# A change to a kernel

A Trainium2 kernel in Tile. Each change is traced through the code before it is run; then its result is given, and at the end why.

## The inputs

From the reference program:

~~~python
D_MODEL = 1024
BATCH = 1
SEQ = 256
DEPTH = 2
PLE_DIM = 256
N_HEADS = 16
HEAD_DIM = 64
ATT_DIM = N_HEADS * HEAD_DIM
NSA_KV_HEADS = 4
NSA_KV_DIM = NSA_KV_HEADS * HEAD_DIM
CMP_BLOCK = 32
CMP_STRIDE = 16
CMP_HIDDEN = 256
SEL_BLOCK = 64
SEL_TOPN = 16
WINDOW = 512
NSA_Q_BLOCK = 64
NSA_PROJ = ATT_DIM + 6 * NSA_KV_DIM + 3 * N_HEADS
MOBA_KV_HEADS = 4
MOBA_KV_DIM = MOBA_KV_HEADS * HEAD_DIM
MOBA_BLOCK = 256
MOBA_TOPK = 3
MOBA_Q_BLOCK = 16
N_GROUPS = 4
EXPERTS_PER_GROUP = 8
N_EXPERTS = N_GROUPS * EXPERTS_PER_GROUP
TOPK_IN_GROUP = 2
D_EXPERT = 128
NORM_EPS = 1e-6
FORCED_SCORE = 1e9
DEPTH_2 = 4
N_MIXERS = 3
N_SUB = 3
D_FF = 2816
MACARON_W = 0.5
N_A = (DEPTH_2 + 2) // 3
N_B = (DEPTH_2 + 1) // 3
N_C = DEPTH_2 // 3
N_A_VRES = max(N_A - 1, 0)
RW_HEAD = 64
RW_HEADS = D_MODEL // RW_HEAD
RW_DECAY_LORA = max(32, int(round(1.8 * D_MODEL ** 0.5 / 32)) * 32)
RW_AAA_LORA = max(32, int(round(1.8 * D_MODEL ** 0.5 / 32)) * 32)
RW_GN_EPS = 64e-5
MB_GROUPS = 8
def setup_inputs(seed=0):
    out = dict(first_inputs(seed))
    for name, value in second_inputs(seed + 1).items():
        if name != "x":
            out[name + "_2"] = value
    return out
def setup_inputs(seed=0):
    import zlib
    import numpy as np
    out = dict(_drawn_inputs(seed))
    spreads = {}
    factors = {'a_ck_pos': 3.877,
     'k_norm_shared': 2.956,
     'b_q_norm': 2.739,
     'moe_b_expert': 2.916,
     'rw_w1_2': 8.0,
     'rw_w2_2': 8.0,
     'rw_a0_2': 8.0,
     'rw_k_k_2': 4.356,
     'rw_k_a_2': 4.149,
     'rw_ln_w_2': 7.653,
     'rw_ln_b_2': 8.0,
     'rw_v0_2': 8.0,
     'rw_v1_2': 3.424,
     'rw_v2_2': 3.397,
     'mb_conv_b_2': 8.0,
     'mb_D_2': 5.038,
     'mb_norm_g_2': 5.744,
     'sw_q_norm_2': 8.0,
     'sw_k_norm_2': 8.0,
     'sw_sinks_2': 200.0}
    for name, (base, spread) in spreads.items():
        noise = np.random.default_rng([zlib.crc32(name.encode()), seed]).standard_normal(out[name].shape)
        drawn = base * np.exp(spread * noise) if base else spread * noise
        out[name] = jnp.asarray(drawn.astype(out[name].dtype))
    for name, factor in factors.items():
        out[name] = (out[name] * factor).astype(out[name].dtype)
    return out
~~~

## The kernel

This version passes the check below. Parts that the changes do not touch are left out, as marked.

~~~python
import numpy as np
from contextlib import ExitStack
import concourse.bass as bass
import concourse.bacc as bacc
import concourse.tile as tile
from concourse import mybir
from concourse.bass_utils import run_bass_kernel_spmd
FT = mybir.dt.float32
I32 = mybir.dt.int32
FR = mybir.dt.float32r
AF = mybir.ActivationFunctionType
OP = mybir.AluOpType
AX = mybir.AxisListType
PSUM = bass.MemoryType.PSUM
DRAM = bass.MemoryType.DRAM
# ... lines 16 to 31 left out
def vec_layout():
# ... lines 33 to 50 left out
    for c in range(4):
        add(f"cw{c}", 32)
# ... lines 53 to 64 left out
def _vecs(x):
# ... lines 66 to 83 left out
    for c in range(4):
        put(f"cw{c}", _chunks(x["mb_conv_w_2"][0, c]))
# ... lines 86 to 210 left out
class Kern:
    def __init__(self, tc, A, out, ctx, nd=44, ns=10):
# ... lines 213 to 215 left out
        self.rawp = ep(name="rawp", bufs=3)
        self.hp = ep(name="hp", bufs=2)
        self.dp = ep(name="dp", bufs=nd)
        self.bp = ep(name="bp", bufs=3)
        self.tp = ep(name="tp", bufs=6)
        self.sp = ep(name="sp", bufs=ns)
        self.pp = ep(name="pp", bufs=3, space=PSUM)
        self.pt = ep(name="pt", bufs=2, space=PSUM)
        self.po = ep(name="po", bufs=2, space=PSUM)
        self.pss = ep(name="pss", bufs=1, space=PSUM)
# ... lines 226 to 237 left out
        self.identR = self.cp.tile([128, 128], FR, name="identR")
        nc.vector.tensor_copy(self.identR, self.ident)
        self.sumR = self.cp.tile([128, 32], FR, name="sumR")
# ... lines 241 to 249 left out
        self.pre, self.lpos, self.bpos, self.blag = [], 8, 2, 1
# ... lines 251 to 257 left out
        self.mod, self.after, self.nx = {}, [], []
# ... lines 259 to 263 left out
    def d(self, name, dt=FT):
        return self.dp.tile([128, 516], dt, name=name, tag="d")[:, :512]
    def t2(self, name, dt=FT):
        return self.tp.tile([128, 512], dt, name=name, tag="t2")
    def big(self, name):
        return self.bp.tile([128, 2048], FT, name=name, tag="big")
    def s(self, name, n=32):
        return self.sp.tile([128, 64], FT, name=name, tag="s")[:, :n]
    def ps(self, name="ps"):
        return self.pp.tile([128, 512], FT, name=name, tag="ps")
    def ptile(self, name="pt"):
        return self.pt.tile([128, 512], FT, name=name, tag="pt")
    def otile(self, name="po"):
        return self.po.tile([128, 512], FT, name=name, tag="po")
    def mm(self, out, lhsT, rhs, start=True, stop=True):
        self.nc.tensor.matmul(out, lhsT, rhs, start=start, stop=stop)
# ... lines 280 to 287 left out
        return self.rawp.tile([128, 2048], FT, name="raw", tag="raw")
    def wtile(self, ap, n, k):
        r = self.raw(ap, n)
        H = self.hp.tile([128, 2048], FR, name="wH", tag="wH")
        L = self.hp.tile([128, 2048], FR, name="wL", tag="wL")
        cuts = lambda c: [(a, min(n, a + c)) for a in range(0, n, c)]
        parts = lambda c: cuts((k + c - 1) // c * (n // k))
        for a, b in parts(self.cut):
            self.nc.scalar.activation(H[:, a:b], r[:, a:b], AF.Copy)
# ... lines 297 to 351 left out
    def fr_list(self, name, n):
        out = []
        for a in range(0, n, 2):
            h, l = self.d(name + "H", FR), self.d(name + "L", FR)
# ... lines 356 to 358 left out
    def split(self, dst, src):
        self.nc.scalar.activation(dst[0], src, AF.Copy)
        self.nc.vector.tensor_tensor(dst[1], src, dst[0], OP.subtract)
# ... lines 362 to 380 left out
            st = self.st = self.pss.tile([128, 512], FT, name="st", tag="st")
# ... lines 382 to 398 left out
    def setup(self):
        self.nx = self.after.pop(0)() if self.after else []
        self.XN = [[] for _ in self.nx]
        self.xt = [None for _ in self.nx]
    def scaled(self, k):
        nc = self.nc
        for n, (g, b) in enumerate(self.nx):
# ... lines 406 to 408 left out
            if k % 2 == 0:
                self.xt[n] = [self.dp.tile([128, 516], FR, name=m, tag="d") for m in ("xnH", "xnL")]
# ... lines 411 to 417 left out
            nc.scalar.activation(h[:, :256], self.X[:, k], AF.Copy, scale=g(k))
            nc.vector.scalar_tensor_tensor(l[:, :256], self.X[:, k], g(k), h[:, :256], op0=OP.mult, op1=OP.subtract)
            self.XN[n].append((h, l))
    def routed(self, k, g):
# ... lines 422 to 431 left out
        if k % 4 == 3:
            for q in range(2):
# ... lines 434 to 436 left out
                x = (self.d("xtH", FR), self.d("xtL", FR))
                self.split(x, px)
                self.XT.append(x)
    def norm_split(self, rb, g, b=None, name="n"):
        nc = self.nc
        out = self.fr_list(name, 8)
        for k in range(8):
            u = self.t2("u")[:, :256]
            nc.vector.scalar_tensor_tensor(u, self.X[:, k], g(k), rb, op0=OP.mult, op1=OP.mult)
            if b is None:
                self.split(out[k], u)
# ... lines 448 to 451 left out
    def out_proj(self, name, ap, X, gate=None, spare=0):
        nc = self.nc
        self.setup()
        for w in range(4):
# ... lines 456 to 459 left out
            for _ in range(spare if w < 3 else 0):
# ... lines 461 to 477 left out
    def q_proj(self, ap, X, rb=None, half=None):
        nc = self.nc
        Q, sel = [], self.load_sel(1)
# ... lines 481 to 492 left out
        def apply(h, r):
            for w in range(2):
# ... lines 495 to 497 left out
                nc.vector.tensor_tensor(Q[2 * h + w], p, Q[2 * h + w], OP.mult)
        W = self.wtile(ap[0], 2048, 8)
        for w in range(4):
# ... lines 501 to 511 left out
            q = self.d("Q")
            nc.vector.tensor_copy(q, p)
            Q.append(q)
# ... lines 515 to 519 left out
        return [Q[t // 2][:, (t % 2) * 256:(t % 2) * 256 + 256] for t in range(8)], lambda: apply(1, r)
# ... lines 521 to 531 left out
    def k_proj(self, ap, X, g, rs=None):
# ... lines 533 to 538 left out
        if rs is None:
            nc.scalar.activation(sq, p, AF.Square)
        else:
            for q in range(2):
                nc.scalar.activation(sq[:, q * 256:q * 256 + 256], p[:, q * 256:q * 256 + 256], AF.Square, scale=rs[:, q:q + 1])
# ... lines 544 to 547 left out
        if rs is not None:
            nc.vector.tensor_tensor(r.rearrange("p (q h) -> p q h", q=2), r.rearrange("p (q h) -> p q h", q=2),
                                    rs.unsqueeze(2).to_broadcast([128, 2, 4]), OP.mult)
# ... lines 551 to 570 left out
    def v_proj(self, ap, X, rs=None):
# ... lines 572 to 576 left out
        for q in range(2):
            self.nc.scalar.activation(v[:, q * 256:q * 256 + 256], p[:, q * 256:q * 256 + 256], AF.Copy, scale=1.0 if rs is None else rs[:, q:q + 1])
        return v.rearrange("p (q c) -> p q c", q=2)
    def pipe(self, units):
        live = []
        for u in units:
            live.append(u)
            live = [g for g in live if next(g, self) is not self]
            self.tick(self.arate)
        while live:
            live = [g for g in live if next(g, self) is not self]
    def attend(self, Q, branches, bias, sink=False, first=None):
# ... lines 589 to 591 left out
        def unit(t, q, bi):
# ... lines 593 to 596 left out
            self.mm(p[:, :, :nk], Q[t][:, q * 128:q * 128 + 128], K[pr][:, :, :nk])
            yield
# ... lines 599 to 609 left out
            yield
# ... lines 611 to 614 left out
            yield
# ... lines 616 to 629 left out
            yield
            P = self.d("PT")
            n = 2 * (q + 1) * 128
            nc.scalar.activation(P[:, :n], pt[:, :n], AF.Copy)
# ... lines 634 to 637 left out
            po = acc[t, q]
            for h in range(2):
                g = 2 * pr + h
                for kt in range(q + 1):
                    self.mm(po[h * 64:h * 64 + 64], V[:, kt, g * 64:g * 64 + 64],
                            P[:, (h * (q + 1) + kt) * 128:(h * (q + 1) + kt) * 128 + 128],
                            first is None and bi == 0 and kt == 0, bi == len(branches) - 1 and kt == q)
            if bi == len(branches) - 1:
                yield
                self.split((OUT[t][0][:, q * 128:q * 128 + 128], OUT[t][1][:, q * 128:q * 128 + 128]), po)
# ... lines 648 to 661 left out
    def compress(self, c, src, norm_g):
        nc = self.nc
        pos = self.v("pos" + c, 0, 32)
        blk = [self.d("blk") for _ in range(2)]
        for hi in range(2):
            for g in range(4):
                rows = slice((g % 2) * 64, (g % 2) * 64 + 64)
                tok = src[rows, (g // 2) * 256:(g // 2) * 256 + 256].rearrange("p (n r) -> p r n", r=16)
                for par in range(2):
                    o = blk[hi][par * 64:par * 64 + 64, :480].rearrange("p (l m) -> p l m", l=8)
                    nc.vector.tensor_tensor(o[:, :, g * 15:g * 15 + 15], tok[:, par::2, hi:hi + 15],
                                            pos[rows, 16 * hi + par:16 * hi + 16:2].unsqueeze(2).to_broadcast([64, 8, 15]), OP.add)
        yield
        p = self.ps()
        for hi in range(2):
            w1 = self.raw(self.A[f"c{c}1"][hi], 2048)
            for lc in range(8):
                self.mm(p[:60, :256], blk[hi][:, lc * 60:lc * 60 + 60], w1[:, lc * 256:lc * 256 + 256], hi + lc == 0, hi == 1 and lc == 7)
        hid = self.t2("hid")
        nc.scalar.activation(hid[:60, :256], p[:60, :256], AF.Gelu_apprx_tanh)
        yield
# ... lines 683 to 686 left out
        if c == "k":
# ... lines 688 to 690 left out
            yield
# ... lines 692 to 698 left out
            yield
# ... lines 700 to 712 left out
            yield out
# ... lines 714 to 719 left out
        for t2 in range(2):
# ... lines 721 to 723 left out
        yield
# ... lines 725 to 734 left out
        yield out
    def nsa(self):
        nc, A = self.nc, self.A
        X = self.XN[0]
        rs, rb = self.rstd_b(True)
# ... lines 740 to 751 left out
        next(ck)
        Ks = self.k_proj(A["nsa_kv"][2], X, self.gain("ak1", "aq"), rs)
        next(cv)
        next(ck)
        Vs = self.v_proj(A["nsa_kv"][3], X, rs)
        next(cv)
        next(ck)
        Ks = Ks()
        next(ck)
        next(cv)
# ... lines 762 to 771 left out
        KC, VCS = next(ck), next(cv)
        Q, rest = self.q_proj(A["nsa_q"], X, rb)
# ... lines 774 to 779 left out
        def compressed(h):
            for q in range(2):
                p = self.ps("sc")[:, :256]
                for t in range(4):
                    self.mm(p[:, t * 64:t * 64 + 64], Q[4 * h + t][:, q * 128:q * 128 + 128], KC[:, h * 64:h * 64 + 64])
                sc = self.t2("sc")[:, :256]
                v3 = sc.rearrange("p (s n) -> p s n", s=8)
                nc.vector.tensor_tensor(sc, p, cb[q][:, h * 256:h * 256 + 256], OP.add)
# ... lines 788 to 791 left out
                nc.scalar.activation(sc, sc, AF.Exp)
# ... lines 793 to 798 left out
                for b in range(2):
                    nc.tensor.transpose(pt[:, b * 128:b * 128 + 128], sc[:, b * 128:b * 128 + 128], self.ident)
                pc = self.d("PC")[:, :256]
                nc.scalar.activation(pc, pt[:, :256], AF.Copy)
                PC[h, q] = pc
        Kw = self.k_proj(A["nsa_kv"][4], X, self.gain("ak2", "aq"), rs)
        rest()
        compressed(0)
        Vw = self.v_proj(A["nsa_kv"][5], X, rs)
# ... lines 808 to 810 left out
        def first(po, t, q):
            o = (t // 4) * 256 + (t % 2) * 128
            self.mm(po, VCS[:, o:o + 128], PC[t // 4, q][:, (t // 2 % 2) * 128:(t // 2 % 2) * 128 + 128], True, False)
        gate = lambda b: (lambda t, q: G[q][:, b * 16 + 2 * t:b * 16 + 2 * t + 2])
        O = self.attend(Q, [(Ks, Vs, gate(1)), (Kw, Vw, gate(2))], bias, first=first)
        self.moe_pre(0)
        self.out_proj("nsa_o", A["nsa_o"], O, spare=2)
    def moba(self):
        A = self.A
        Xk, X = self.XN
        rs, rb = self.rstd_b(True)
        Q, rest = self.q_proj(A["mo_q"], X, rb)
        K = self.k_proj(A["mo_kv"][0], Xk, self.gain("ks", "bq"), rs)
        rest()
        V = self.v_proj(A["mo_kv"][1], Xk, rs)
        bias = self.load_alibi()
        K = K()
        O = self.attend(Q, [(K, V, None)], bias)
        self.moe_pre(1)
        self.out_proj("mo_o", A["mo_o"], O, spare=2)
    def swa(self, i):
        A = self.A
        X = self.adaln(i, 1)
        Q, rest = self.q_proj(A["swq"], X)
# ... lines 835 to 840 left out
        O = self.attend(Q, [(K, V, None)], lambda t, h: m, sink=True)
        self.out_proj("swo", A["swo"], O, self.gate(i, 1))
    def mraw(self, n, ap):
        kinds = ("raw", "wH", "wL", "raw", "wH", "wL", "raw", "big", "big", "big", "d", "d", "d")
        k = kinds[n] if n < 13 else kinds[(n - 14) % 13]
        if k == "d":
            t = [self.d("mp") for _ in range(4)]
# ... lines 848 to 854 left out
    def moe_loads(self, i):
        A = self.A
        return [A["mgu"][i, 4 * Q + e] if e < 4 else A["mdn"][i, 4 * Q + 2 * e - 8:4 * Q + 2 * e - 6].rearrange("e p c -> p e c")
                for Q in range(8) for e in range(6)]
    def moe_pre(self, i):
        self.pre = [None] * 10
        for ap in self.moe_loads(i)[10:14]:
            t = [self.d("mp") for _ in range(4)]
# ... lines 863 to 865 left out
    def moe(self, i):
# ... lines 867 to 875 left out
        lg = self.t2("lg")
        nc.vector.tensor_copy(lg[:36, :256], self.rt[:36, :256])
        pt = self.ptile()
        for q in range(2):
            nc.tensor.transpose(pt[:, q * 64:q * 64 + 36], lg[:36, q * 128:q * 128 + 128], self.ident[:36, :36])
        XT = self.XT
        Xt = lambda q, k, s: XT[2 * (k // 4) + q][s][:, (k % 4) * 128:(k % 4) * 128 + 128]
        z = self.d("route")
        at = lambda o, n: z[:, o:o + 2 * n].rearrange("p (q n) -> p q n", q=2)
        bc = lambda t, n: t.to_broadcast([128, 2, n])
        l3, e4, pen = at(0, 36), at(72, 4), at(80, 4)
        gm, gs, t0, m1, m2, w1, w2 = (at(88 + 2 * c, 1) for c in range(7))
        el, o1, o2, tmp, cw, rs = (at(112 + 64 * c, 32) for c in range(6))
        tt, red = nc.vector.tensor_tensor, nc.vector.tensor_reduce
        c2 = lambda n, k: self.cc(n)[:, :k].unsqueeze(1).to_broadcast([128, 2, k])
        for q in range(2):
            nc.vector.scalar_tensor_tensor(l3[:, q], pt[:, q * 64:q * 64 + 36], r[:, q:q + 1], self.v(f"rb{i}", 0, 36), op0=OP.mult, op1=OP.add)
        g4 = l3[:, :, 0:4]
        red(gm[:, :, 0], g4, AX.X, OP.max)
        tt(e4, g4, bc(gm, 4), OP.subtract)
        nc.scalar.activation(e4, e4, AF.Exp)
        red(gs[:, :, 0], e4, AX.X, OP.add)
        tt(pen, g4, bc(gm, 4), OP.is_equal)
        tt(pen, pen, c2("w32", 4), OP.mult)
        red(t0[:, :, 0], pen, AX.X, OP.max)
        tt(pen, pen, bc(t0, 4), OP.is_equal)
        nc.vector.tensor_scalar(pen, pen, -1.0, 1e30, op0=OP.add, op1=OP.mult)
        for q in range(2):
            tt(el[:, q].rearrange("p (g e) -> p g e", g=4), l3[:, q, 4:36].rearrange("p (g e) -> p g e", g=4),
               pen[:, q].unsqueeze(2).to_broadcast([128, 4, 8]), OP.add)
        for mx, o in ((m1, o1), (m2, o2)):
            red(mx[:, :, 0], el, AX.X, OP.max)
            tt(o, el, bc(mx, 32), OP.is_equal)
            tt(o, o, c2("w32", 32), OP.mult)
            red(t0[:, :, 0], o, AX.X, OP.max)
            tt(o, o, bc(t0, 32), OP.is_equal)
            if o is o1:
                nc.vector.scalar_tensor_tensor(el, o, -2e30, el, op0=OP.mult, op1=OP.add)
        tt(w2, m2, m1, OP.subtract)
        nc.scalar.activation(w2, w2, AF.Exp)
        nc.scalar.activation(self.junk, w2[:, 0], AF.Silu)
        asg = tmp
        tt(asg, o1, o2, OP.add)
        pr = self.ptile("rank")
        on = self.ones[:, 0:1].to_broadcast([128, 128])
        self.mm(pr[:, 0:64], self.cc("ls"), tmp.rearrange("p q n -> p (q n)"), True, False)
        self.mm(pr[:, 32:64], on, asg[:, 0], False, True)
        nc.vector.scalar_tensor_tensor(w1, w2, 1.0, gs, op0=OP.add, op1=OP.mult)
        nc.vector.reciprocal(w1, w1)
        tt(w2, w2, w1, OP.mult)
        tt(rs, pr[:, 0:64].rearrange("p (q n) -> p q n", q=2), asg, OP.mult)
        tt(o1, o1, bc(w1, 32), OP.mult)
        tt(o2, o2, bc(w2, 32), OP.mult)
        tt(cw, o1, o2, OP.add)
        i32 = self.cc("i32")
        G = [None] * 4
        for h in range(2):
            for q in range(2):
                g = G[2 * q + h] = self.d("G", FR)
                tt(g.rearrange("p (e s) -> p e s", e=16), rs[:, q, 16 * h:16 * h + 16].unsqueeze(2).to_broadcast([128, 16, 32]),
                   i32.unsqueeze(1).to_broadcast([128, 16, 32]), OP.is_equal)
        Gh = lambda q, e0, n: G[2 * q + e0 // 16][:, (e0 % 16) * 32:(e0 % 16) * 32 + 32 * n]
        RC = self.d("RC", FR)[:, :160].rearrange("p (q m c) -> p q m c", q=2, m=8)
        for q in range(2):
            nc.vector.tensor_scalar(o1[:, q], cw[:, q], r[:, q:q + 1], None, op0=OP.mult)
            for s, c in ((r[:, q:q + 1].to_broadcast([128, 8]), slice(0, 2)), (o1[:, q].rearrange("p (m e) -> p m e", m=8), slice(2, 10))):
                h, l = RC[:, q, :, c.start:c.stop:2], RC[:, q, :, c.start + 1:c.stop:2]
                if c.start == 0:
                    h, l = h[:, :, 0], l[:, :, 0]
                nc.scalar.activation(h, s, AF.Copy)
                tt(l, s, h, OP.subtract)
        SC, XG, YS = {}, {}, []
        def gather(b):
            for k in range(8):
                px = self.ps("xg")[:, :256]
                for q in range(2):
                    self.mm(px, Xt(q, k, 0), Gh(q, 8 * b, 8), q == 0, False)
                    self.mm(px, Xt(q, k, 1), Gh(q, 8 * b, 8), False, q == 1)
                if k % 2 == 0:
                    x = self.d("XG")
# ... lines 956 to 961 stand in the diff
            for c in range(2):
                for q in range(2):
                    self.mm(pc[:, 10 * c:10 * c + 10], Gh(q, 8 * b + 4 * c, 4), RC[:, q, 2 * b + c], q == 0, q == 1)
            t = self.s("SC", 24)
            nc.vector.tensor_copy(t[:, 4:24], pc[:, :20])
            c = t[:, 0:4].rearrange("p (m c) -> p m c", m=2)
            pc = t[:, 4:24].rearrange("p (m c) -> p m c", m=2)
            tt(c[:, :, 0], pc[:, :, 0], pc[:, :, 1], OP.add)
            for e in range(4):
                rows = slice(32 * e, 32 * e + 32)
                tt(c[rows, :, 1], pc[rows, :, 2 + 2 * e], pc[rows, :, 3 + 2 * e], OP.add)
            SC[b] = c
        def experts(Q):
            Wg, Wd = WT[6 * Q:6 * Q + 4], WT[6 * Q + 4:6 * Q + 6]
            pe = self.ps("pe")
            sl = lambda e: slice((Q % 2) * 128 + e * 32, (Q % 2) * 128 + e * 32 + 32)
            for k in range(8):
                for e in range(4):
                    wg = Wg[e][k // 2][:, (k % 2) * 256:(k % 2) * 256 + 256] if type(Wg[e]) is list else Wg[e][:, k * 256:k * 256 + 256]
                    self.mm(pe[32 * e:32 * e + 32, :256], XG[k, Q // 2][:, sl(e)], wg, k == 0, k == 7)
            t = self.t2("eh")
            c = SC[Q // 2][:, Q % 2]
            nc.scalar.activation(t[:, :128], pe[:, :128], AF.Silu, scale=c[:, 0:1])
            nc.vector.scalar_tensor_tensor(t[:, :128], pe[:, 128:256], c[:, 1:2], t[:, :128], op0=OP.mult, op1=OP.mult)
            pt = self.ptile("hT")
            nc.tensor.transpose(pt[:, :128], t[:, :128], self.ident)
            nc.vector.tensor_copy(t[:, 128:256], pt[:, :128])
            ys = []
            for h in range(2):
                pd = self.ps("pd")
                for e in range(4):
                    wd = Wd[e // 2]
                    self.mm(pd[32 * e:32 * e + 32], t[:, 128 + 32 * e:160 + 32 * e],
                            wd[(e % 2) * 2 + h] if type(wd) is list else wd[:, (e % 2) * 1024 + h * 512:(e % 2) * 1024 + h * 512 + 512])
                yy = (self.d("ysH", FR), self.d("ysL", FR))
                self.split(yy, pd)
                ys.append(yy)
            YS.append(ys)
        def scatter(Q):
            pt = self.ptile("gt")
            for c in range(2):
                for q in range(2):
                    self.mm(pt[:, c * 256 + q * 128:c * 256 + q * 128 + 128], Gh(q, 4 * Q + 4 * c, 4), self.identR)
            gt = self.d("GT", FR)
            nc.scalar.activation(gt, pt, AF.Copy)
            self.spare = Q == 6
# ... lines 1008 to 1013 stand in the diff
                    o = po[:, m * 256:m * 256 + 256]
                    for c in range(2):
                        y_ = YS[Q + c][k // 4]
                        g = gt[:, c * 256:c * 256 + 256]
                        self.mm(o, y_[0][:, (k % 4) * 128:(k % 4) * 128 + 128], g, c == 0, False)
                        self.mm(o, y_[1][:, (k % 4) * 128:(k % 4) * 128 + 128], g, False, c == 1)
                if Q < 6:
                    x2 = self.X[:, 2 * w:2 * w + 2].rearrange("p a b -> p (a b)")
                    tt(x2, po, x2, OP.add)
                else:
                    for m in range(2):
                        self.resid(2 * w + m, po[:, m * 256:m * 256 + 256])
        def plan():
            y, z = self.s("more", 64), self.s("more", 64)
            cnt, xb, cum, idx, off = y[:, 0:32], y[:, 32:64], z[:, 0:32], z[:, 32:48], z[:, 48:64]
            T = self.t2("T").rearrange("p (b e) -> p b e", b=16)
            pk = self.ptile("count")
            self.mm(pk[:, 0:64], on, tmp.rearrange("p q n -> p (q n)"))
            nc.vector.tensor_copy(xb, pk[:, 32:64])
            tt(cnt, pk[:, 0:32], xb, OP.add)
            nc.vector.tensor_scalar(xb, cnt, 32.0, None, op0=OP.is_gt)
            for k in range(2, 8):
                nc.vector.scalar_tensor_tensor(xb, cnt, 32.0 * k, xb, op0=OP.is_gt, op1=OP.add)
            nc.vector.tensor_tensor_scan(cum, self.zero[:, 0:1].to_broadcast([128, 32]), xb, 0.0, OP.add, OP.add)
            tt(T, cum.unsqueeze(1).to_broadcast([128, 16, 32]), self.cc("i32")[:, :16].unsqueeze(2).to_broadcast([128, 16, 32]), OP.is_lt)
            red(idx, T, AX.X, OP.add)
            nc.vector.tensor_scalar(idx, idx, 31.0, None, op0=OP.min)
            tt(T, T, xb.unsqueeze(1).to_broadcast([128, 16, 32]), OP.mult)
            red(off, T, AX.X, OP.add)
            tt(off, self.cc("i32")[:, :16], off, OP.subtract)
            nc.vector.tensor_scalar(off, off, 32.0, None, op0=OP.mult)
            tt(cum[:, 0:1], cum[:, 31:32], self.ones[:, 0:1], OP.subtract)
            nc.vector.tensor_scalar(cum[:, 0:1], cum[:, 0:1], 0.0, None, op0=OP.max)
            ii = self.sp.tile([128, 64], I32, name="ii", tag="s")
            nc.vector.tensor_copy(ii[:, 0:16], idx)
            nc.vector.tensor_copy(ii[:, 16:17], cum[:, 0:1])
            return ii, off
        def load(ii):
            e = nc.values_load(ii, min_val=0, max_val=31, engines=[mybir.EngineType.SP, mybir.EngineType.DVE])
            wg, wd = [self.d("lw") for _ in range(4)], [self.d("lw") for _ in range(2)]
            for k in range(4):
                nc.sync.dma_start(wg[k], A["mgu"][i, bass.ds(e, 1), :, k * 512:k * 512 + 512].rearrange("o p c -> (o p) c"))
            for k in range(2):
                nc.sync.dma_start(wd[k], A["mdn"][i, bass.ds(e, 1), :, k * 512:k * 512 + 512].rearrange("o p c -> (o p) c"))
            return e, wg, wd
# ... lines 1059 to 1071 stand in the diff
            if Q == 0:
                ii, off = plan()
            if Q == 1:
                self.P = self.fr_list("p", 2)
                for k in range(2):
# ... lines 1077 to 1090 stand in the diff
        s = self.s("ls", 8)
        for q in range(2):
            nc.vector.tensor_tensor(s[:, q:q + 1], rs[:, q, bass.ds(e, 1)], off, OP.subtract)
            nc.vector.tensor_tensor(s[:, 2 + 2 * q:3 + 2 * q], cw[:, q, bass.ds(e, 1)], rt[:, q:q + 1], OP.mult)
            nc.vector.tensor_copy(s[:, 3 + 2 * q:4 + 2 * q], rt[:, q:q + 1])
        gf, gr = self.t2("lgf")[:, :64], self.t2("lgr", FR)[:, :64]
        for q in range(2):
            for g in (gf, gr):
                nc.vector.tensor_scalar(g[:, q * 32:q * 32 + 32], self.cc("i32"), s[:, q:q + 1], None, op0=OP.is_equal)
        px = self.ps("lx")
        for k in range(8):
            for q in range(2):
                for h in range(2):
                    self.mm(px[:, k * 32:k * 32 + 32], Xt(q, k, h), gr[:, q * 32:q * 32 + 32], q + h == 0, q + h == 2)
        xg = self.t2("lxg")
        nc.vector.tensor_copy(xg[:, :256], px[:, :256])
# ... lines 1107 to 1114 stand in the diff
                k = 2 * g + c
# ... lines 1116 to 1121 stand in the diff
        for q in range(2):
            self.mm(pc[:32, 0:2], gf[:, q * 32:q * 32 + 32], s[:, 2 + 2 * q:4 + 2 * q], q == 0, q == 1)
        nc.vector.tensor_copy(s[:32, 6:8], pc[:32, 0:2])
# ... lines 1125 to 1130 stand in the diff
        ys = []
# ... lines 1132 to 1145 stand in the diff
        nc, A = self.nc, self.A
        X, rb = self.XN[0], self.rstd_b()
        P = self.P
        self.setup()
        Wp = self.wtile(A["pp"][i], 2048, 8)
        for w in range(4):
            W = self.wtile(A["pg"][i, w], 2048, 8)
            pg, pj = self.ps("pg"), self.otile("pj")
            Wq = (Wp[0][:, 2 * w:2 * w + 2], Wp[1][:, 2 * w:2 * w + 2])
            for m in range(2):
                self.mm3(pg[:, m * 256:m * 256 + 256], W, m * 128, m * 128 + 128, X)
                self.mm3(pj[:, m * 256:m * 256 + 256], Wq, m * 128, m * 128 + 128, P)
            sg = self.t2("sg")
            nc.vector.tensor_tensor(sg.rearrange("p (m c) -> p m c", m=2), pg.rearrange("p (m c) -> p m c", m=2),
                                    rb.unsqueeze(1).to_broadcast([128, 2, 256]), OP.mult)
            nc.scalar.activation(sg, sg, AF.Sigmoid)
            nc.vector.tensor_tensor(sg, pj, sg, OP.mult)
            for m in range(2):
                self.resid(2 * w + m, sg[:, m * 256:m * 256 + 256])
    def ada_start(self):
        nc, A = self.nc, self.A
        c = self.s("c", 8)
        nc.scalar.dma_start(c, A["c"])
        nc.scalar.activation(c, c, AF.Silu)
        self.cb = self.cp.tile([128, D], FT, name="cb")
        for h in range(2):
            p = self.otile("cb")
            for k in range(4):
                self.mm(p[:, k * 128:k * 128 + 128], c[:, 4 * h + k:4 * h + k + 1].to_broadcast([128, 128]), self.ident)
            nc.vector.tensor_copy(self.cb[:, h * 512:h * 512 + 512], p)
        self.raws = {}
    def ada_queue(self, i):
        self.raws[i] = self.cp.tile([128, 2, 72], FT, name=f"modr{i}", tag="modr", bufs=2)
        self.mod[i] = self.cp.tile([128, 72], FT, name=f"mod{i}")
        self.nc.sync.dma_start(self.mod[i], self.A["adab"][i])
        self.bg += [(i, b) for b in range(36)]
    def ada_load(self):
        if self.bg:
            i, b = self.bg.pop(0)
            w = self.buffer() if self.rate else self.big("raw")
            self.nc.sync.dma_start(w, self.A["adaw"][i, b])
            self.ready.append((i, b, w))
    def ada_run(self):
        if not self.ready and self.spare:
            self.ada_load()
        if self.ready:
            i, b, w = self.ready.pop(0)
            self.since = 0
            for h in range(2):
                for m in range(2):
                    wm = w[:, m * D + h * 512:m * D + h * 512 + 512]
                    self.nc.vector.tensor_tensor_reduce(wm, wm, self.cb[:, h * 512:h * 512 + 512], 1.0, 0.0, OP.mult, OP.add,
                                                        self.raws[i][:, h, 2 * b + m:2 * b + m + 1])
    def ada_done(self, i, s):
        nc = self.nc
        while any(u[0] == i and u[1] < 12 * s + 12 for u in self.ready + self.bg):
            self.ada_run()
        m = self.mod[i][:, s * 24:s * 24 + 24]
        for h in range(2):
            nc.vector.tensor_tensor(m, m, self.raws[i][:, h, s * 24:s * 24 + 24], OP.add)
        nc.vector.scalar_tensor_tensor(m[:, 8:16], m[:, 8:16], 1.0, self.v(f"ng{i}{s}", 0, 8), op0=OP.add, op1=OP.mult)
        if s != 1:
            nc.vector.tensor_scalar(m[:, 16:24], m[:, 16:24], 0.5, None, op0=OP.mult)
    def shift(self, i, s):
        return lambda k: self.mod[i][:, s * 24 + k:s * 24 + k + 1]
    def scale(self, i, s):
        return lambda k: self.mod[i][:, s * 24 + 8 + k:s * 24 + 9 + k]
    def gate(self, i, s):
        return lambda k: self.mod[i][:, s * 24 + 16 + k:s * 24 + 17 + k]
    def adaln(self, i, s):
        return self.norm_split(self.rstd_b(), self.scale(i, s), self.shift(i, s))
    def lora_rows(self, p, W, c0, c1, row, xs, k):
        self.mm(p[row:row + c1 - c0], W[:, k, c0:c1], xs, k == 0, k == 7)
    def rwkv(self, i, j):
        nc, A = self.nc, self.A
        vres = j > 0
        cutl, self.cutl = self.cutl, 2
        rb = self.rstd_b()
        self.hold()
        pair = lambda T, k: T[k // 2][:, (k % 2) * 256:(k % 2) * 256 + 256]
# ... lines 1226 to 1245 left out
        def mixes(c):
            t = [self.d("mx") for _ in range(4)]
# ... lines 1248 to 1252 left out
        def mixed(c, name):
            X = self.fr_list(name, 8)
            for k in range(8):
                self.split(X[k], mix(c, k))
            return X
        def proj(widx, X, name, out):
            for w in range(4):
# ... lines 1260 to 1271 left out
                else:
                    nc.scalar.activation(o, p, AF.Copy)
                yield
        def lora2(W, X, base, name, dst=None):
            out = []
            for w in range(4):
# ... lines 1278 to 1285 left out
                if base is None:
                    nc.scalar.activation(o, p, AF.Copy)
# ... lines 1288 to 1293 left out
        next(kproj)
        l1a = self.raw(A[f"l1a{j}"], 1024)[:, :1024].rearrange("p (k c) -> p k c", k=8)
        xw, xa = mixes(1), mixes(4)
        next(kproj)
# ... lines 1298 to 1305 left out
        next(kproj)
        a = lora2([l2(1)], [tw], lambda k: vj("a0", k), "a")
        rproj = proj(0, mixed(0, "rx"), "r", r)
        next(kproj)
# ... lines 1310 to 1312 left out
        for k in range(8):
# ... lines 1314 to 1319 left out
            self.split(Xv[k], u)
# ... lines 1321 to 1331 left out
        st = self.otile("kst")
# ... lines 1333 to 1350 left out
        def prep(w):
# ... lines 1352 to 1368 left out
            for m in range(2):
# ... lines 1370 to 1374 left out
                for hh in range(2):
                    rows = slice(hh * 64, hh * 64 + 64)
                    o = hh * 64
                    nc.scalar.activation(a4[rows, :, o:o + 64], c4(kw, m)[rows], AF.Copy, scale=-1.0)
# ... lines 1379 to 1382 left out
        def inter(w):
            for k in (2 * w, 2 * w + 1):
# ... lines 1385 to 1394 left out
                for hh in range(2):
                    rows = slice(hh * 64, hh * 64 + 64)
                    nc.scalar.activation(x4(am)[rows, :, 0:64], x4(pe_)[rows, :, hh * 64:hh * 64 + 64], AF.Copy)
                AM.append(am)
        def reads(w):
            for m in range(2):
# ... lines 1401 to 1405 left out
                nc.scalar.activation(bt, pt, AF.Copy)
# ... lines 1407 to 1420 left out
        next(rproj)
        prep(0)
        for w in range(4):
            if w < 3:
                prep(w + 1)
                next(rproj)
# ... lines 1427 to 1429 left out
        def late():
# ... lines 1431 to 1433 left out
            yield
            yield from proj(2, Xv, "v", v)
            GG, BO = (self.hp.tile([128, 2048], FT, name=n, tag=n) for n in ("wH", "wL"))
            lora2([l2(2), l2(3)], [g1, g2], None, "g", GG)
            yield
# ... lines 1439 to 1442 left out
        def bonus(w):
# ... lines 1444 to 1449 left out
            for m in range(2):
# ... lines 1451 to 1453 left out
                nc.scalar.activation(gg[:, sl], gg[:, sl], AF.Copy, scale=vj("ln_w", k))
# ... lines 1455 to 1459 left out
        for jj in range(31):
            if jj % self.rj == 0:
                next(lt, None)
# ... lines 1463 to 1471 left out
        for _ in lt:
            pass
        bd = [self.big("bd")]
        nc.gpsimd.memset(bd[0], 0.0)
        two = (nc.vector.tensor_copy, lambda o, i: nc.scalar.activation(o, i, AF.Copy))
# ... lines 1477 to 1489 left out
        for half in range(2):
# ... lines 1491 to 1501 left out
            for kq in range(4):
# ... lines 1503 to 1506 left out
                gt = self.d("GT")
                nc.scalar.activation(gt, pg, AF.Copy)
                GT.append(gt)
        Y, O = [], []
        SU, SP, state = {}, {}, [None]
        Z = [[self.d("Z") for _ in range(2)] for _ in range(2)]
# ... lines 1513 to 1515 left out
        def values(c):
            SV = SU[c] = self.big("sv")[:, :1024]
            for hf in range(2):
# ... lines 1519 to 1522 left out
                nc.scalar.activation(SV[64:128, hf * 512:hf * 512 + 512], pt[64:128], AF.Copy)
        def solve(c):
# ... lines 1525 to 1528 left out
            else:
                S = self.d("SP")
                nc.vector.tensor_tensor(y3(S), y3(state[0]), bc(WC[:, c - 1]), OP.mult)
                nc.scalar.activation(s4[:, :, 0], y3(S[0:64]), AF.Copy)
                nc.vector.tensor_copy(s4[:, :, 1], y3(S[64:128]))
                SP[c] = S
                for hf in range(2):
                    z4 = Z[c % 2][hf].rearrange("p (k h v) -> p k h v", k=4, h=2)
                    for hh in range(2):
                        rows = slice(hh * 64, hh * 64 + 64)
                        nc.scalar.activation(z4[rows, :, hh], y3(S[rows])[:, 4 * hf:4 * hf + 4], AF.Copy)
# ... lines 1540 to 1544 left out
            nc.scalar.activation(s4[:, :, 0], y3(pu[0:64]), AF.Copy)
# ... lines 1546 to 1558 left out
            py = self.otile("py")
# ... lines 1560 to 1583 left out
        def parts(c):
            if not O:
                O.extend((self.d("OH", FR), self.d("OL", FR)) for _ in range(4))
            for w in range(4):
                h, l = (t.rearrange("p (m t) -> p m t", m=2)[:, :, c * 64:c * 64 + 64] for t in O[w])
                y = Y[c][:, w * 128:w * 128 + 128].rearrange("p (m t) -> p m t", m=2)
                nc.scalar.activation(h, y, AF.Copy)
# ... lines 1591 to 1610 left out
    def mamba(self, i):
# ... lines 1612 to 1632 left out
        acs = self.d("acs", FR)[:64, :256]
        nc.scalar.activation(acs[:32], ac, AF.Copy, scale=-1.0)
# ... lines 1635 to 1643 left out
        load = lambda: self.wtile(order.pop(0), 2048, 8) if order else None
        W = load()
        def renew():
            nonlocal W
            W = load()
# ... lines 1649 to 1654 left out
        def conv(w, name):
            p = proj()
            o = self.d(name)
            for m in range(2):
# ... lines 1659 to 1661 left out
                for s_ in range(1, 4):
                    nc.vector.scalar_tensor_tensor(y[:, s_:], x[:, :256 - s_], self.v(f"cw{3 - s_}", n), y[:, s_:], op0=OP.mult, op1=OP.add)
# ... lines 1664 to 1668 left out
        st = self.pss.tile([128, 512], FT, name="gst", tag="st")
        Y = []
        h4 = lambda t: t.rearrange("p (h c) -> p h c", h=4)
        def inside(g, xs):
            B, C = pr(Bs, g), pr(Cs, g)
            out = []
            for c in range(2):
# ... lines 1676 to 1689 left out
                nc.scalar.activation(cb[:, 128:n], pc[:, 128:n], AF.Copy)
# ... lines 1691 to 1706 left out
        def group(g, xs, z):
            out, E = inside(g, xs)
            yield
            yv = self.t2("yv")
            for c in range(2):
                q = slice(c * 128, c * 128 + 128)
                cb, xd, G = out[c]
                if c == 0:
# ... lines 1715 to 1717 left out
                    nc.scalar.activation(state[:, :256], pst[:, :256], AF.Copy)
                py = self.otile("py")
# ... lines 1720 to 1728 left out
                if c == 0:
                    yield
# ... lines 1731 to 1735 left out
            yield
# ... lines 1737 to 1748 left out
        def normed(b, rn):
            O.extend(self.fr_list("O", 8))
            for g in range(4 * b, 4 * b + 4):
                if g:
                    yield
                p = self.ps("gb")
                self.mm(p[:, :256], self.ident[:4, g % 4:g % 4 + 1].to_broadcast([4, 128]), rn)
                for t_ in range(2):
                    u = self.t2("u")[:, :256]
                    nc.vector.scalar_tensor_tensor(u, Y[g][:, t_ * 256:t_ * 256 + 256], self.v("mng", 2 * g + t_), p[:, :256], op0=OP.mult, op1=OP.mult)
                    self.split(O[2 * g + t_], u)
        ps = {}
# ... lines 1761 to 1770 left out
        for g in range(8):
            xs = conv(8 + g, "xs")
            next(older, None)
            next(last, None)
            if g == 5:
                no = normed(0, chain(0))
            if g > 5:
                next(no)
            z = zproj()
            next(last, None)
            if g > 5:
                next(no, None)
            older, last = last, group(g, xs, z)
            next(last)
        self.setup()
        next(older, None)
        next(last)
        out(0, 0)
        next(last)
        out(1, 0)
        next(last, None)
        out(2, 0)
        for _ in normed(1, chain(1)):
            pass
        for w, h in ((0, 1), (1, 1), (2, 1), (3, 0), (3, 1)):
            out(w, h)
    def ffn(self, i, s):
# ... lines 1798 to 1802 left out
        G = [self.d("g", FR) for _ in range(NF)]
        XF = []
        def normed(k):
            f, u = self.d("xf", FR), self.t2("u")[:, :256]
# ... lines 1807 to 1810 left out
        for j in range(NF):
# ... lines 1812 to 1823 left out
            else:
# ... lines 1825 to 1831 left out
                nc.scalar.activation(t[:, :256], pa[:, 256:], AF.Copy)
                nc.vector.tensor_tensor(t[:, :256], pa[:, :256], t[:, :256], OP.add)
                nc.scalar.activation(t[:, :256], t[:, :256], AF.Silu)
                nc.scalar.activation(t[:, 256:], pb[:, 256:], AF.Copy)
                nc.vector.tensor_tensor(t[:, 256:], pb[:, :256], t[:, 256:], OP.add)
                nc.vector.tensor_tensor(t[:, 256:], t[:, 256:], t[:, :256], OP.mult)
            self.split((G[j][:, :256], G[j][:, 256:]), t[:, 256:])
# ... lines 1839 to 1857 left out
def run_all(K):
# ... lines 1859 to 1871 left out
    K.after = [lambda: by("ln_mix0"), moe(0), lambda: by("ln_ple0"), lambda: by("kv_norm", "ln_mix1"), moe(1), lambda: by("ln_ple1"), ada(0, 0)]
# ... lines 1873 to 1885 left out
    for i in range(4):
# ... lines 1887 to 1891 left out
        elif i == 1:
# ... lines 1893 to 1916 left out
~~~

## The check

Each version is built for the chip and then run in the instruction-level simulator with its race detector on. The run must end, and the outputs must be finite and agree with the reference within bounds. A version can fail by a data race, a semaphore race, a deadlock, NaN or inf, wrong values, a read of memory that it has not written, or a refusal by the build. The simulator fills memory that was never written with NaN and refuses most reads of bytes that still belong to an earlier tile. Tile gives a tile its slot at its first write; tiles of one tag take their slots in the order in which the code first writes them, while other ready work may be reordered; a deadlock over slots is found when the kernel is built. The race detector takes semaphore waits and drains, with what follows from them, as order. Queue order serves between TensorE's matmuls and transposes, except in the row-tile case below; on another engine it does not order a compute instruction's write after an earlier compute instruction's read, whatever the distance. It also counts as data races, when nothing orders them, two engines on one PSUM bank and 32-partition quadrant, reads included; two matmuls from different row tiles of one tiling mode into one bank and quadrant; and two Pool instructions in which different Q7 cores both read or both write the same 16 partitions, the cores being counted from each operand's start partition. A wait on an engine's compute instruction covers its earlier compute instructions. Most reads of SBUF or PSUM bytes last written under another tensor's name are refused, padding included.

## Change 1, to the kernel above

~~~diff
--- before.py
+++ after.py
@@ -956,6 +956,7 @@
                 XG[k, b] = x[:, k % 2 * 256:k % 2 * 256 + 256]
                 if k % 2:
                     nc.vector.tensor_copy(XG[k, b], px)
+                    yield
                 else:
                     nc.scalar.activation(XG[k, b], px, AF.Copy)
             pc = self.ptile("sc")
@@ -1008,6 +1009,7 @@
             if Q == 6:
                 self.setup()
             for w in range(4):
+                yield
                 po = self.otile("sc")
                 for m in range(2):
                     k = 2 * w + m
@@ -1059,13 +1061,15 @@
         def more(ii, off):
             n = nc.values_load(ii[0:1, 16:17], min_val=0, max_val=14)
             with self.tc.For_i(0, n, 1) as b:
-                self.moe_block(load(ii[0:1, 1:16][:, bass.ds(b, 1)]), off[:, 1:16][:, bass.ds(b, 1)], rs, cw, Xt, r)
-        gather(0)
+                for _ in self.moe_block(load(ii[0:1, 1:16][:, bass.ds(b, 1)]), off[:, 1:16][:, bass.ds(b, 1)], rs, cw, Xt, r):
+                    pass
+        every = lambda g: [None for _ in g]
+        every(gather(0))
         pT = self.t2("pT")
         nc.scalar.dma_start(pT, A["p"][i])
         for Q in range(8):
-            if Q % 2 == 0 and Q:
-                gather(Q // 2)
+            if Q % 2 == 0 and Q and Q != self.bpos + self.blag + 1:
+                every(gather(Q // 2))
             if Q == self.lpos:
                 more(ii, off)
             experts(Q)
@@ -1077,14 +1081,18 @@
                     self.split(self.P[k], pT[:, k * 256:k * 256 + 256])
             if Q == self.bpos:
                 block = load(ii[0:1, 0:1])
-            if Q == self.bpos + self.blag:
-                self.moe_block(block, off[:, 0:1], rs, cw, Xt, r)
             for n in range(len(WT), min(48, 6 * Q + 6 + 14)):
                 WT.append(self.mraw(n, loads[n]))
             if Q == 7 and self.lpos == 8:
                 more(ii, off)
-            if Q % 2:
-                scatter(Q - 1)
+            if Q == self.bpos + self.blag:
+                blk, sc, ga = self.moe_block(block, off[:, 0:1], rs, cw, Xt, r), scatter(Q - 1), gather((Q + 1) // 2)
+                for g in (blk, sc, ga, ga, blk, ga, ga, blk, sc, blk, sc, blk, sc, sc):
+                    next(g, None)
+                for g in (ga, blk, sc):
+                    every(g)
+            elif Q % 2:
+                every(scatter(Q - 1))
     def moe_block(self, block, off, rs, cw, Xt, rt):
         nc = self.nc
         e, wg, wd = block
@@ -1107,8 +1115,9 @@
         pg = self.ptile("lg")
         for q in range(2):
             nc.tensor.transpose(pg[:32, q * 128:q * 128 + 128], gf[:, q * 32:q * 32 + 32], self.ident)
-        gt = self.t2("lgt")
+        gt = self.t2("lgt", FR)
         nc.vector.tensor_copy(gt[:32, :256], pg[:32, :256])
+        yield
         p4 = self.ps("lp4")
         for c in range(2):
             for g in range(4):
@@ -1116,6 +1125,7 @@
                 self.mm(p4[32 * g:32 * g + 32, :256], xg[:, k * 32:k * 32 + 32], wg[g][:, c * 256:c * 256 + 256], c == 0, c == 1)
         x4 = self.t2("lx4")
         nc.scalar.activation(x4[:, :256], p4[:, :256], AF.Copy)
+        yield
         pe = self.ps("lpe")
         self.mm(pe[:32, :256], self.cc("sum4"), x4[:, :256])
         pc = self.ptile("lc")
@@ -1125,6 +1135,7 @@
         t = self.t2("leh")
         nc.scalar.activation(t[:32, :128], pe[:32, :128], AF.Silu, scale=s[:32, 7:8])
         nc.vector.scalar_tensor_tensor(t[:32, :128], pe[:32, 128:256], s[:32, 6:7], t[:32, :128], op0=OP.mult, op1=OP.mult)
+        yield
         ph = self.ptile("lh")
         nc.tensor.transpose(ph[:, :32], t[:32, :128], self.ident[:32, :32])
         nc.vector.tensor_copy(t[:, 128:160], ph[:, :32])
@@ -1132,14 +1143,16 @@
         for h in range(2):
             pd = self.ps("lpd")
             self.mm(pd[:32], t[:, 128:160], wd[h])
-            yy = self.d("lys")
-            nc.scalar.activation(yy[:32], pd[:32], AF.Copy)
+            yy = self.d("lys", FR), self.d("lys", FR)
+            self.split([y[:32] for y in yy], pd[:32])
             ys.append(yy)
+        yield
         for w in range(4):
             po = self.otile("lsc")
             for m in range(2):
                 k = 2 * w + m
-                self.mm(po[:, m * 256:m * 256 + 256], ys[k // 4][:32, (k % 4) * 128:(k % 4) * 128 + 128], gt[:32, :256])
+                for n in range(2):
+                    self.mm(po[:, m * 256:m * 256 + 256], ys[k // 4][n][:32, (k % 4) * 128:(k % 4) * 128 + 128], gt[:32, :256], n == 0, n == 1)
             x2 = self.X[:, 2 * w:2 * w + 2].rearrange("p a b -> p (a b)")
             nc.vector.tensor_tensor(x2, po, x2, OP.add)
     def ple(self, i):
~~~

### Trace

1. The diff, hunk by hunk.
   - `gather` yields after each odd k (tags "ps", "d").
   - `scatter` yields before each w (tag "po").
   - `more` drains `moe_block`. `every` drains `gather(0)`, and the `gather` at Q == `bpos + blag + 1` is skipped.
   - At Q == `bpos + blag` the `WT.append` loop now stands before the block, and block, scatter and the next gather run interleaved.
   - `gt` in `moe_block` becomes FR (tag "t2"), and a yield follows.
   - Yields follow `x4` and `leh`.
   - `lys` becomes an FR pair per half: four "d" tiles, formerly two.
   - A yield follows, then two matmuls per output half, `n == 0` starting and `n == 1` stopping.

2. Generators and indices. `bpos, blag = 2, 1`, so the interleave is at Q = 3. It holds `scatter(2)` and `gather(2)`, and the skip is at Q = 4. `experts(4)` reads `XG[k, 2]` and `SC[2]`. `gather(2)` writes both before Q = 4, the `SC` part in the final `every(ga)`. XG is complete, and every visible caller drains its generator.

3. Trips of the tuple.
   - blk1 ends at the copy into `gt`.
   - sc1 writes "gt" in "pt" and `GT` in "d".
   - ga1 is k = 0, 1 and ga2 is k = 2, 3.
   - blk2 is `p4` and `x4`.
   - ga3 and ga4 are k = 4..7.
   - blk3 is `pe`, `pc`, `leh`.
   - sc2 is w = 0.
   - blk4 is `ph`, `pd` and the `lys` tiles.
   - sc3 is w = 1, blk5 is the four additions, and sc4 and sc5 are w = 2, 3.

   All the work is issued once.

4. Is the FR form legal and exact? `gt` holds 0 or 1, written by `tensor_copy` into an FR tile. `split` writes high and low parts from `pd[:32]`, with one PSUM tensor input in the subtract. Both matmul operands are FR on partitions 0 to 31. The m = 0 group closes before m = 1 starts in that bank, so the bank-wide clear of the written bits, as the Trainium skill's PSUM page states, cuts no open sum. Values stay right.

5. Is `self.X` raced? `scatter(2)` and blk5 both do `tensor_tensor(x2, po, x2, OP.add)` on the Vector engine, and Tile tracks the accesses. Only the order of addition changes. "t2" in blk holds lgf, lgr, lxg, lgt, lx4, leh: six tiles for six buffers, and the two other generators take none at Q = 3.

6. Slots of "d" (`nd=44` by default; the constructing call is left out). Which tiles are still to be read when Q = 3 leaves `experts(3)`?
   - `XT`: two groups of k, two q, high and low: 8.
   - `z`, whose `rs` and `cw` the block reads: 1.
   - `G`: 4.
   - `RC`: 1.
   - `self.P = fr_list("p", 2)`: 2.
   - `lw` loaded at Q = 2: four wg and two wd, 6.
   - `YS[2]` and `YS[3]`, which `scatter(2)` reads: 8.
   - Weights: for n ≥ 14 the kind is `kinds[(n - 14) % 13]`, "d" at n = 24, 25, 26 and 37, 38, 39. The bound `6 * Q + 20` gives 26 at Q = 1 and 32 at Q = 2, so 24, 25 and 26 are in, four tiles each, all for `experts(4)`: 12.

   The sum is 8 + 1 + 4 + 1 + 2 + 6 + 8 + 12 = 42. XG of b = 1 was last read by the `pe` matmuls of `experts(3)`, so it is free.

7. Does this count agree with the passing code? There the block came first: 42 + 2 `lys` = 44, exactly `nd`. Then 6 + 2 go free, weight 37 brings it to 40 and `GT` to 41. It fits, and it reaches the constant precisely.

8. New order. The append loop at Q = 3 runs n = 32..37. (37 - 14) % 13 = 10, kind "d", so four `mp` tiles are asked for with two slots free. The third waits until a live tile is released. All tiles of this tag are first written in code order, so `GT`, the XG tiles of `gather(2)` and the `lys` tiles wait behind it.

9. Could ready work further down free a slot? The first candidates are the four wg tiles, released by the `p4` matmuls, which take no "d" tile themselves. Their output `p4` is a "ps" tile, though. After `lx`, the "ps" order is xg k = 0, k = 1, k = 2, k = 3, then `lp4`, with 3 buffers. The tiles k = 0, 1, 2 fill them. k = 3 needs one of them released and `lp4` needs a second one released.

10. The releases of k = 0 and k = 1 are `nc.scalar.activation(XG[k, b], px, AF.Copy)` and `nc.vector.tensor_copy(XG[k, b], px)`. Both write the first XG tile of b = 2, a "d" tile that stands behind `mp` 3, `mp` 4 and `GT`. Reaching it takes 42 + 4 + 1 + 1 = 48 slots against 44. So `lp4` waits for two of k = 0, 1, 2, each of which waits for an XG slot, the XG slot waits for the `mp` tiles, and these wait for wg, which only `lp4` releases.

11. Other ways out of the cycle.
    - `YS[2]` and `YS[3]` are released by scatter's matmuls, which read `GT` as moving operand. `GT` is behind the same wait.
    - wd is read after `leh`, which depends on `p4`.
    - Weights 24 to 26 are read by `experts(4)`, which needs `XG[k, 2]`.
    - `XT`, `G` and `RC` are read by later gathers, `z` by `more`, and `P` by `ple`.

    None of the 42 can go first. Tiles hidden in left-out lines could only raise the count.

12. Weighing. The FR pair, the bank flags, the additions to X and the indices all close. The slot cycle over "d" and "ps" follows from code order alone, so it is met on every schedule, and it comes while the kernel is built. It would fail to form only if the left-out constructor call passed a larger `nd`, and the exact 44 of step 7 speaks for the default. The forecast is a deadlock over tile slots at Q = 3 of the first `moe`.

Verdict before the run: it deadlocks (chance of passing: 10 in 100).

### Result

The version deadlocked.

~~~text
DeadlockException: Deadlock detected!
Tile st_4333 (needed by I-4334, InstMatmult from kernel.py::279) is waiting for a slot of tag 'st' (without tag= or offset=, a tile's tag is its name) of pool 'pss' (bufs=1); all of that tag's slots are held by st_3911.
Tile xg_3139 (needed by I-3140, InstMatmult from kernel.py::279) is waiting for a slot of tag 'ps' of pool 'pp' (bufs=3); all of that tag's slots are held by xg_3119, xg_3126, xg_3132.
Tile GT_3117 (needed by I-3118, InstActivation from kernel.py::1007) is waiting for a slot of tag 'd' of pool 'dp' (bufs=44); all of that tag's slots are held by G_2511, G_2513, RC_2515, lw_2954, lw_2955, lw_2956, lw_2957, lw_2958, lw_2959, mp_2759, mp_2760, mp_2761, mp_2762, mp_2767, mp_2768, mp_2769, mp_2770, mp_2966, mp_2967, mp_2968, mp_2969, mp_3051, mp_3052, mp_3053, mp_3054, pH_2745, pL_2746, route_2468, xtH_2237, xtH_2246, xtH_2413, xtH_2422, xtL_2238, xtL_2247, xtL_2414, xtL_2423, ysH_2930, ysH_2939, ysH_3028, ysH_3037, ysL_2931, ysL_2940, ysL_3029, ysL_3038.
Tile mw_3355 (needed by I-3356, InstDMACopy from kernel.py::853) is waiting for a slot of tag 'raw' of pool 'rawp' (bufs=3); all of that tag's slots are held by mw_2974, mw_2980, mw_3043.
Tile mw_3357 (needed by I-3358, InstDMACopy from kernel.py::853) is waiting for a slot of tag 'wH' of pool 'hp' (bufs=2); all of that tag's slots are held by mw_2976, mw_2982.
Tile mw_3359 (needed by I-3360, InstDMACopy from kernel.py::853) is waiting for a slot of tag 'wL' of pool 'hp' (bufs=2); all of that tag's slots are held by mw_2978, mw_3041.
Tile mw_3426 (needed by I-3427, InstDMACopy from kernel.py::853) is waiting for a slot of tag 'big' of pool 'bp' (bufs=3); all of that tag's slots are held by mw_3045, mw_3047, mw_3049.
If the tiles on a line above must be live at the same time, raise bufs= for their tag or give some of them another tag.
  line 1917, in kernel: with tile.TileContext(nc) as tc:
~~~

## Trying a fix

Steps 8 to 10 found this cycle. In the message mp_3051 to mp_3054, weight 37, fill tag "d" (44; two G already released), so GT_3117 waits, while xg_3139 waits behind three "ps" tiles. The append loop moved ahead set it off; it must follow the interleave.

~~~diff
--- before.py
+++ after.py
@@ -1082,6 +1082,4 @@
             if Q == self.bpos:
                 block = load(ii[0:1, 0:1])
-            for n in range(len(WT), min(48, 6 * Q + 6 + 14)):
-                WT.append(self.mraw(n, loads[n]))
             if Q == 7 and self.lpos == 8:
                 more(ii, off)
@@ -1094,4 +1092,6 @@
             elif Q % 2:
                 every(scatter(Q - 1))
+            for n in range(len(WT), min(48, 6 * Q + 6 + 14)):
+                WT.append(self.mraw(n, loads[n]))
     def moe_block(self, block, off, rs, cw, Xt, rt):
         nc = self.nc
~~~

Without weight 37, 40 "d" tiles stay live once the G pair goes. GT and two XG tiles make 43; `lp4` then frees four wg. Two more XG make 41, wd leaves and four lys make 43 of 44. The append follows after block and scatter release theirs. At Q = 1 and 5 it now follows scatter too, which lowers the count. The narrow margin and left-out lines, and any race hidden by the deadlock, are the remaining risk. Chance of passing: 84 in 100.

The patched version passed the check.

The run confirms that this order builds and passes; the patched version was not run on a chip. It cures the fault and keeps the three-way interleave. It gives up issuing weights 32 to 37 ahead of the interleave at Q = 3, and at Q = 1 and 5 the loads now follow `scatter`; at even Q the order is unchanged, and at Q = 7 no weight is left to load. By the count, holding back only weight 37 at Q = 3 would be enough and narrower, so "it must follow the interleave" is stricter than needed; that form was not run. In the forecast, "At Q = 1 and 5 ... lowers the count" is false for Q = 5: weights 44 to 47 take no "d" tile. The slot counts of the patched version were not observed.

## Why change 1 failed

The deciding rule comes from the check's statement: tiles of one tag are first written in code order, so work that would free a full tag cannot help when it must queue behind tiles waiting for that tag. Before the change, `moe_block` ran ahead of the append loop and of both `scatter` and `gather`, so at Q = 3, once `experts(3)` had taken its tiles, it released its weights before any further "d" tile but its own `lys` was asked for.

On a chip. The build stops while the instructions are being ordered, so no program exists and nothing reaches a chip.

The trace in hindsight. The forecast was right, by the cycle that steps 9 and 10 trace; those decided it.

Step 6's sum of 42 is right for the moment it names, but it does not credit a release: `Gh(q, 4 * Q + 4 * c, 4)` in `scatter(2)` is the last reader of the first `G` pair and needs no `d` slot, so two of the four go free and 40 stay held.

Step 8, "The third waits", holds only until that pair is released: 40 + 4 = 44, so all four `mp` tiles fit, and `GT` is the first tile that stays waiting.

Step 10, "48 slots against 44": 46, with the `G` pair released; and "these wait for wg" holds for `GT`, not for the `mp` tiles.

Step 11, "None of the 42 can go first": two `G` tiles did, since later gathers read only the second pair.

Step 7, "42 + 2 `lys` = 44, exactly `nd`", is false: the four wg tiles are last read by the `p4` matmuls, which come before the first `lys` tile, and their slots can serve it. The old order did not need 44 there, so the sum is no evidence for `nd`.

Step 12 guessed `nd` from a left-out call; the message prints `bufs=44`.

To carry over. When generators are interleaved in Tile, write each tag's first writes in the new code order and count live tiles. Then check whether the work that frees one full tag must queue behind tiles of another tag that themselves wait for the first, crediting releases by ready work that needs no slot of the full tag.
